# State-space layer followed by dilated-window attention with gated output projections

A Trainium2 kernel in Tile, and a series of changes to it. Each change is traced through the code, then its result is given.

The kernel runs a state-space layer and then an attention layer over 512 sequence tokens and 8 × 4 sample tokens, with most products split into high and low float32r parts. In the attention part, `units` lists generators (`attend`, `sample`, `combine`) that are started and resumed in steps, and `run` advances a filler generator between the steps. The filler computes query and gate projections in pairs by a seven-product Winograd scheme, 12 matmuls per block, and then the output projection. Query tiles live in the seven slots of tag `qp`, attention PSUM tiles in the five slots of tag `ss`, filler PSUM tiles in the three slots of tag `pj`, and large SBUF tiles in a 13-slot slab. Tile derives the semaphores from the order in which the code reads and writes each tile.

## The inputs

The reference program's inputs, by name, type and shape:

~~~text
x_prompt: float32 [1, 512, 1024]
x_sample: float32 [8, 4, 1024]
state_ssm: float32 [1, 8, 32, 64, 128]
state_conv: float32 [1, 8, 3, 3072]
cache_kv: float32 [8, 1024, 2, 8, 128]
a_norm: float32 [1, 1024]
a_w_in: float32 [1, 1024, 5152]
a_conv_w: float32 [1, 4, 3072]
a_conv_b: float32 [1, 3072]
a_dt_bias: float32 [1, 32]
a_A_log: float32 [1, 32]
a_D: float32 [1, 32]
a_gate_norm: float32 [1, 2048]
a_w_out: float32 [1, 2048, 1024]
rel_bias: float32 [32, 24]
kv_norm: float32 [1024]
w_kv: float32 [1024, 2048]
b_norm: float32 [1, 1024]
b_w_in: float32 [1, 1024, 4096]
b_w_out: float32 [1, 1024, 1024]
final_norm: float32 [1024]
~~~

## The kernel

This version passes the check below. Parts that the changes do not touch are left out, as marked.

~~~python
import math
from contextlib import ExitStack
import numpy as np
import concourse.bacc as bacc
import concourse.bass as bass
import concourse.tile as tile
from concourse import mybir
from concourse._compat import with_exitstack
from concourse.masks import make_identity
F32 = mybir.dt.float32
F32R = mybir.dt.float32r
AF = mybir.ActivationFunctionType
ALU = mybir.AluOpType
AX = mybir.AxisListType
D = 1024
SEQ = 512
NB = 8
TS = 4
T = SEQ + NB * TS
HA = 256
HB = T - HA
KD = D // 128
NH = 32
HP = 64
NG = 4
NST = 128
INNER = 2048
CONV = 3072
NCT = CONV // 128
ATH = 8
PAST = 1024
NU = 640
SK = NU + TS
V0N = 32 * 63
V1N = 160
VN = V0N + 2 * V1N
EPS = 1e-5
NEG = -1e30
SLAB = 13
Z_AT = {1: range(2, 4), 2: range(4, 6), 3: range(6, 16)}
IN_ORDER = []
# ... lines 42 to 44 left out
        IN_ORDER[3:3] = [("z", 0), ("z", 1)]
    IN_ORDER += [("z", _i) for _i in Z_AT.get(_g, ())]
OCN, SKIP = 2, 1
POOL_A = (0, 1, 2, 3)
POOL_B = (0, 1, 2)
PRO, OFF, PACE = 9, 8, (57, 62, 64, 44)
LA, FILL, SLOW = 2, (24, 20), 44
TH = T // 2
PE_ = SEQ - TH
def _bucket(dist):
    n = np.maximum(dist, 0)
    nf = np.maximum(n, 1).astype(np.float32)
    large = 16 + (np.log(nf / np.float32(16.0)) / np.float32(math.log(2048 / 16)) * np.float32(16.0)).astype(np.int32)
    return np.where(n < 16, n, np.minimum(large, 31))
def _one_hot(dist, valid):
    oh = np.zeros((33, dist.size), np.float32)
    d = np.where(valid, dist, 0).reshape(-1)
    v = valid.reshape(-1)
    col = np.arange(d.size)
    oh[_bucket(d)[v], col[v]] = 1.0
    oh[32, col[~v]] = 1.0
    return oh
def _union():
    low = np.arange(512)
    return np.concatenate([low[low % 16 < TS], np.arange(512, PAST)])
def _bias_one_hots():
# ... lines 71 to 75 left out
    i = 127 - np.arange(V1N)
    parts = [
        _one_hot(d0, (d0 >= 0) & (d0 <= 128)),
        _one_hot(4 * i, i >= 0),
# ... lines 80 to 83 left out
    for dil, nw in ((1, 128), (4, 128), (16, 128)):
        for t in range(TS):
            dd = PAST + t - pos
            smp.append(_one_hot(dd, (dd >= 0) & (dd % dil == 0) & (dd // dil <= nw)))
    return np.concatenate(parts, 1), np.stack(smp, 1)
def _consts():
    tri = (np.arange(128)[:, None] <= np.arange(128)[None, :]).astype(np.float32)
# ... lines 91 to 114 left out
):
# ... lines 116 to 118 left out
    def pin(ins):
        if pinned[0]:
            tc.keep_in_program_order(ins)
    hold = tc.keep_in_program_order
    def mm(*a, **k):
        pin(nc.tensor.matmul(*a, **k))
    def transpose(*a):
        pin(nc.tensor.transpose(*a))
    const = ctx.enter_context(tc.tile_pool(name="const", bufs=1))
    slab = ctx.enter_context(tc.tile_pool(name="slab", bufs=SLAB))
    wpool = ctx.enter_context(tc.tile_pool(name="wpool", bufs=2))
    psum = ctx.enter_context(tc.tile_pool(name="psum", bufs=1, space=bass.MemoryType.PSUM))
    dram = ctx.enter_context(tc.tile_pool(name="dram", bufs=1, space=bass.MemoryType.DRAM))
    def half(name, dt=F32, shape=(128, 4, T)):
        return slab.tile(list(shape), dt, name=name, tag="s")
    def pj(name, cols=512):
        return psum.tile([128, cols], F32, name=name, tag="pj", bufs=3)
    def pss(name, shape=(128, 512)):
        return psum.tile(list(shape), F32, name=name, tag="ss", bufs=5)
    def f32(ap):
        return ap.bitcast(F32)
# ... lines 140 to 142 left out
    gn = const.tile([128, 56], F32, name="gn")
    dma(gn, gains)
    g_a, g_gate, g_kv, g_b, g_f = gn[:, 0:8], gn[:, 8:24], gn[:, 24:32], gn[:, 32:40], gn[:, 40:48]
    ident = const.tile([128, 128], F32, name="ident")
    make_identity(nc, ident)
    ones = const.tile([128, 128], F32, name="ones")
    nc.vector.memset(ones, 1.0)
    inv = const.tile([128, 2], F32, name="inv")
# ... lines 151 to 153 left out
    epst = const.tile([128, 1], F32, name="epst")
    nc.vector.memset(epst, EPS)
    warm = const.tile([128, 1], F32, name="warm")
    nc.scalar.activation(warm, epst, AF.Sqrt)
    csts = const.tile([128, 166], F32, name="csts")
    nc.gpsimd.dma_start(csts, cst)
    tri, smask, sel, hls = csts[:, 0:128], csts[:, 128:144], csts[:, 144:160], csts[:, 160:166]
    def fetch_w(src):
        raw = wpool.tile([128, 8, 128], F32, name="wraw", bufs=3)
        dma(raw, src)
        return raw
    def split_w(raw, both=None, lo_eng=nc.vector, fixed=False):
        if both is None:
            hi = wpool.tile([128, 8, 128], F32R, name="whi", bufs=2)
            lo = wpool.tile([128, 8, 128], F32R, name="wlo", bufs=2)
# ... lines 169 to 176 left out
    def load_w(src, both=None, lo_eng=nc.vector):
        raw = fetch_w(src)
        with tc.high_priority():
            return split_w(raw, both, lo_eng)
    def hi_lo_rows(out, src, c, rows=128):
        nc.scalar.activation(out, src, AF.Copy, scale=hls[0:rows, c + 1:c + 2])
        nc.vector.scalar_tensor_tensor(out, src, hls[0:rows, c:c + 1], f32(out), op0=ALU.mult, op1=ALU.add)
    def thrice(dst, src):
        nc.gpsimd.tensor_copy(dst[:, :, 0:3 * TS].rearrange("p b (r c) -> p b r c", r=3),
                              src.rearrange("p (b c) -> p b c", c=TS)[:, :, None, :].to_broadcast([128, src.shape[1] // TS, 3, TS]))
# ... lines 187 to 200 left out
    def full(*a, **k):
        for _ in proj_steps(*a, **k):
            pass
    BLK = (0, 128, 256, 384, T - 128)
    def ms_add(ms, sq, inv, first, last):
        for b, c0 in enumerate(BLK):
            mm(ms[:, b:b + 1], sq[:, c0:c0 + 128], inv, start=first and b == 0, stop=last, skip_group_check=True)
    def rstd_of(ms):
        sd = const.tile([128, 5], F32, name="sd", bufs=2)
# ... lines 210 to 220 left out
        rs = const.tile([128, T], F32, name="rstd", tag="rstd", bufs=2)
# ... lines 222 to 224 left out
    def rstd_fin(ms, n, b0s, dg, scale=1.0, later=False, keep=lambda ins: ins):
        nb = len(b0s)
        sd = const.tile([128, 5], F32, name="sd", bufs=2)
# ... lines 228 to 233 left out
        def spread():
            rp = pss("rp")
            mm(rp[:, 0:n], ones, dg[:, 0:n], start=True, stop=True)
            return rp
        return spread if later else spread()
    h1d = dram.tile([128, KD, T], F32, name="h1d")
    bvd = dram.tile([8, 32, VN], F32, name="bvd")
    bsd = dram.tile([8, 3, TS, SK], F32, name="bsd")
    aed = dram.tile([2, 128, 128], F32, name="aed")
    sed0 = dram.tile([128, 2, 8], F32, name="sed0")
    sed = dram.tile([2, NH, 32], F32, name="sed")
    vnd = dram.tile([NB, TS, ATH, 128], F32, name="vnd")
    kvd = dram.tile([ATH, 128, T + SEQ], F32, name="kvd")
    def dap(t, off, ap):
        a = t[:]
        return bass.AP(tensor=a.tensor, offset=a.offset + off, ap=ap)
    actx = ExitStack()
    wk = actx.enter_context(tc.tile_pool(name="wk_a", bufs=2))
    ac = actx.enter_context(tc.tile_pool(name="ac", bufs=1))
    def tt(name, cols=T):
        return wk.tile([128, cols], F32, name=name, tag="t", bufs=4)
# ... lines 255 to 260 left out
    wd = wk.tile([128, 8, 32], F32, name="wd", bufs=1)
    dma(wd, w_dt)
    dcs = ac.tile([128, 2], F32, name="dcs")
# ... lines 264 to 267 left out
    cvp = ac.tile([128, NCT, 5], F32, name="cvp")
    dma(cvp, convp)
    scv = ac.tile([128, NCT, NB, 3], F32, name="scv")
    dma(scv, sconv)
    dsk = ac.tile([128, 16], F32, name="dsk")
    dma(dsk, dskip)
    cvo = ac.tile([128, NCT, 27], F32, name="cvo")
    sqx = [half("sqx0"), half("sqx1")]
    def by_row(t, c0):
        return t[:, c0:c0 + NB * TS].rearrange("p (b c) -> p b c", c=TS)
    def conv_in(ti, pa):
        cb = tt("cb", 3 + SEQ + NB * 7)
        cs = cb[:, 3 + SEQ:].rearrange("p (b c) -> p b c", c=7)
        nc.gpsimd.memset(cb[:, 0:3], 0.0)
        nc.gpsimd.tensor_copy(cs[:, :, 0:3], scv[:, ti])
        nc.scalar.copy(cb[:, 3:3 + HA], pa[:, 0:HA])
        return cb, cs
    def conv_in2(cbs, pb):
        cb, cs = cbs
        nc.scalar.copy(cb[:, 3 + HA:3 + SEQ], pb[:, 0:SEQ - HA])
        nc.scalar.copy(cs[:, :, 3:7], by_row(pb, SEQ - HA))
    first = [16, 20, 0]
    def part(t, k, c0, c1):
        return t[k // 4][:, k % 4, c0:c1]
    rs_x = const.tile([128, T], F32, name="rstd", tag="rstd", bufs=2)
    msx = [pss("msa"), pss("msb")]
    def x_sum(i, k, n, first_, last):
        c0, c1 = ((0, HA), (HA, T))[i]
        for kk in range(k, k + n):
            mm(msx[i][:, 0:c1 - c0], ones, part(sqx, kk, c0, c1), start=first_ and kk == k, stop=last and kk == k + n - 1)
    def x_rstd(i):
        c0, c1 = ((0, HA), (HA, T))[i]
        hold(nc.scalar.activation(rs_x[:, c0:c1], msx[i][:, 0:c1 - c0], AF.Sqrt, bias=epst, scale=1.0 / D))
    def x_inv(c0, c1):
        hold(nc.vector.reciprocal(rs_x[:, c0:c1], rs_x[:, c0:c1]))
    def x_mul(k, c0, c1):
        xk = part(x_t, k, c0, c1)
        hold(nc.vector.scalar_tensor_tensor(xk, xk, g_a[:, k:k + 1], rs_x[:, c0:c1], op0=ALU.mult, op1=ALU.mult))
    def x_high(k, c0, c1):
        hold(nc.scalar.activation(part(x_h, k, c0, c1), part(x_t, k, c0, c1), AF.Copy))
    def x_low(k, c0, c1):
        hold(nc.vector.tensor_tensor(part(x_l, k, c0, c1), part(x_t, k, c0, c1), f32(part(x_h, k, c0, c1)), op=ALU.subtract))
# ... lines 310 to 332 left out
    hi = wpool.tile([128, 8, 128], F32R, name="whi", bufs=2)
    lo = wpool.tile([128, 8, 128], F32R, name="wlo", bufs=2)
# ... lines 335 to 338 left out
    def square_b(k):
        hold(nc.scalar.activation(part(sqx, k, HA, T), part(x_t, k, HA, T), AF.Square))
# ... lines 341 to 375 left out
    tok = ac.tile([128, 6, 3, NH], F32, name="tok")
    dec = ac.tile([128, 12, NH], F32, name="dec")
    nega = ac.tile([128, 1], F32, name="nega")
    dp = [None]
    def dt_proj():
        dp[0] = pss("dp")
        for k in range(KD):
            for j in range(4):
                xk = x_t[k // 4][:, k % 4, :]
                o = dp[0][32 * j:32 * j + 32]
                mm(o[:, 0:128], wd[:, k, :], xk[:, 128 * j:128 * j + 128], start=k == 0, stop=False, skip_group_check=True)
                mm(o[:, 128:136], wd[:, k, :], xk[:, SEQ + 8 * j:SEQ + 8 * j + 8], start=False, stop=k == KD - 1,
                   skip_group_check=True)
# ... lines 389 to 423 left out
    def spread_decays():
        dx = pss("dx")
        mm(dx[:, 0:384], ones, dgs.rearrange("p a b -> p (a b)"), start=True, stop=True)
        dv = dx[:, 0:384].rearrange("p (r j h) -> p r j h", r=3, j=4)
        nc.scalar.copy(dec[:, 0:4], dv[:, 0])
        nc.scalar.copy(dec[:, 4:12].rearrange("p (j r) h -> p r j h", r=2), dv[:, 1:3])
# ... lines 430 to 444 left out
    def conv(ti, pa, pb, out):
        cbs = conv_in(ti, pa)
        conv_in2(cbs, pb)
        conv_out(ti, cbs, out)
# ... lines 449 to 462 left out
    def samp(a):
        v = a[:, SEQ + 3:SEQ + 4]
        return bass.AP(tensor=v.tensor, offset=v.offset, ap=[v.ap[0], [7, NB], [1, TS]])
    def bc(ap, n):
        return ap[:, :, None].to_broadcast([ap.shape[0], ap.shape[1], n])
    BT, CT = half("BT"), half("CT")
# ... lines 469 to 471 left out
    ssq = ac.tile([128, T], F32, name="ssq")
    def conv_dst(ti):
        if ti >= 16:
            return (BT if ti < 20 else CT)[:, ti % 4, :]
        if ti % 4 == 0:
            xs_t[ti // 4] = half("xs")
        return xs_t[ti // 4][:, ti % 4, :]
    def conv_tile(ti, w):
        pa, pb = pj("pa"), pj("pb")
        yield from proj_steps(pa, [w], x_h, x_l, 0, HA)
        yield from proj_steps(pb, [w], x_h, x_l, HA, T)
        conv(ti, pa[:, 0:HA], pb[:, 0:HB], conv_dst(ti))
    def z_part(g, i, th, p, c0, c1):
        p = p[:, 0:c1 - c0]
        nc.scalar.activation(th[:, c0:c1], p, AF.Tanh, scale=0.5)
        nc.vector.scalar_tensor_tensor(uz_t[g][:, i, c0:c1], th[:, c0:c1], 1.0, p, op0=ALU.add, op1=ALU.mult)
# ... lines 488 to 499 left out
    def gate_skip(g):
        v, xs = v_t[g], xs_t[g]
        for i in range(4):
            vi = v[:, i, :]
            nc.vector.scalar_tensor_tensor(vi, xs[:, i, :], dsk[:, 4 * g + i:4 * g + i + 1], vi, op0=ALU.mult, op1=ALU.add)
        v_done.add(g)
        for i in range(z_done.get(g, 0)):
            gate_mul_a(g, i)
# ... lines 508 to 518 left out
    def ssm_chunk(g, c):
# ... lines 520 to 525 left out
        m_t = wk.tile([128, 8, 128], F32, name="m", bufs=2)
# ... lines 527 to 537 left out
        bt = wk.tile([128, 128], F32, name="btok")
        nc.scalar.copy(bt, cbp[:, 128:256])
        xph = xp.rearrange("p a (h d) -> p (a h) d", d=HP)
        xdt = wk.tile([128, 8, HP], F32, name="xdt", tag="xd", bufs=3)
        nc.vector.tensor_tensor(xdt, xph, bc(tok[:, c, 1, hs], HP), op=ALU.mult)
        xdd = wk.tile([128, 8, HP], F32, name="xdd", tag="xd", bufs=3)
        nc.vector.tensor_tensor(xdd, xph, bc(tok[:, c, 2, hs], HP), op=ALU.mult)
        cbm = wk.tile([128, 128], F32, name="cbm")
# ... lines 546 to 548 left out
        if c:
            ea = wk.tile([128, 4, 128], F32, name="ea", bufs=1)
# ... lines 551 to 556 left out
        sn = wk.tile([128, 8, HP], F32, name="st")
# ... lines 558 to 578 left out
    def ssm_quad(g, q):
        xs, v, G = xs_t[g], v_t[g], grp[g]
        hs = slice(8 * g, 8 * g + 8)
        if q == 0:
            bp = wk.tile([128, 2, 4, 32], F32, name="bp", bufs=1)
            cp = wk.tile([128, 2, 4, 32], F32, name="cp", bufs=1)
# ... lines 585 to 589 left out
            as_ = wk.tile([128, 8, 32], F32, name="as", bufs=1)
            dma(as_, dap(sed, 8 * g * 32, [[0, 128], [32, 8], [1, 32]]))
            es = wk.tile([128, 4, 32], F32, name="es", bufs=1)
# ... lines 593 to 598 left out
        for jp in range(2):
            s_t.append(wk.tile([128, 2, 512], F32, name="s0", bufs=2))
            dma(s_t[jp], s0[g, :, 4 * q + 2 * jp:4 * q + 2 * jp + 2, :])
        xpd = wk.tile([128, 4, 4, 32], F32, name="xpd", bufs=1)
# ... lines 603 to 615 left out
        bt = wk.tile([128, 128], F32R, name="btr", bufs=1)
        hi_lo_rows(bt, cbp[:, 128:256], 0)
        cbm = wk.tile([128, 16], F32, name="cbs")
        with tc.high_priority():
            nc.vector.tensor_tensor(cbm, cbp[:, 0:16], smask, op=ALU.mult)
        yos = wk.tile([128, 512], F32, name="yos", bufs=1)
        nc.scalar.copy(yos, yo)
        xph = xp.rearrange("p a (h d) -> p (a h) d", d=HP)
        xdt = wk.tile([128, 8, HP], F32, name="xdt", tag="xd", bufs=3)
        with tc.high_priority():
            nc.vector.tensor_tensor(xdt, xph, bc(tok[:, 4 + q, 1, hs], HP), op=ALU.mult)
        xdd = wk.tile([128, 8, HP], F32, name="xdd", tag="xd", bufs=3)
        with tc.high_priority():
            nc.vector.tensor_tensor(xdd, xph, bc(tok[:, 4 + q, 2, hs], HP), op=ALU.mult)
        xr = wk.tile([128, 8, HP], F32R, name="xr", bufs=1)
        hi_lo_rows(xr, xdd, 2)
        ms = wk.tile([128, 8, 16], F32, name="ms")
# ... lines 633 to 648 left out
        tmp = wk.tile([128, 4, 4, TS], F32, name="ytmp")
# ... lines 650 to 653 left out
        def update(j):
            up = pss("up", (128, 8, HP))
            mm(up.rearrange("p a b -> p (a b)"), bt[32 * j:32 * j + 32, :],
               xr[32 * j:32 * j + 32].rearrange("p a b -> p (a b)"), start=True, stop=True)
            sv = s_t[j // 2][:, j % 2, :].rearrange("p (a b) -> p a b", b=HP)
            nc.vector.tensor_tensor(sv, up, sv, op=ALU.add)
            if j % 2:
                nc.scalar.dma_start(ssmS[g, :, 4 * q + j - 1:4 * q + j + 1, :], s_t[j // 2])
# ... lines 662 to 665 left out
    def v_split(g, i):
        gg = g_gate[:, 4 * g + i:4 * g + i + 1]
        if i == 0:
            v_h[g], v_l[g] = half("vh", F32R), half("vl", F32R)
        nc.scalar.activation(v_h[g][:, i, :], v_t[g][:, i, :], AF.Copy, scale=gg)
        nc.vector.scalar_tensor_tensor(v_l[g][:, i, :], v_t[g][:, i, :], gg, f32(v_h[g][:, i, :]),
                                       op0=ALU.mult, op1=ALU.subtract)
    v_h, v_l = [None] * 4, [None] * 4
    def filler_a():
        nxt = load_w(w_in[5])
        for i, (kind, t) in enumerate(IN_ORDER):
# ... lines 677 to 684 left out
            if kind == "z" and t in (13, 14):
                for j in range(4):
                    v_split(t - 13, j)
    def run(n):
        for _ in range(n):
            if next(fill, 0) == 0:
                return
# ... lines 692 to 736 left out
    wk = bctx.enter_context(tc.tile_pool(name="wk_b", bufs=2))
    h1 = [wk.tile([128, 4, T], F32, name=f"h1_{i}", bufs=1) for i in range(2)]
    def perm(ap, n):
        return ap.rearrange("p (n i r) -> p n r i", n=n, r=4)
    def blk(ap, n):
        return ap.rearrange("p (n r i) -> p n r i", n=n, r=4)
    h_h = [half("hh0", F32R), half("hh1", F32R)]
    h_l = [half("hl0", F32R), half("hl1", F32R)]
    hss = wk.tile([128, T], F32, name="hss", bufs=1)
    def h1_tile(m, pa, pb):
        xk = wk.tile([128, T], F32, name="xk", bufs=2)
# ... lines 748 to 760 left out
        sq = wk.tile([128, T], F32, name="sqb", bufs=2)
        nc.scalar.activation(sq, hm, AF.Square)
        (nc.gpsimd if m < KD - 1 else nc.vector).tensor_tensor(hss, hss, sq, op=ALU.add)
    def load_out(m):
        return [load_w(w_out[m, :, 0:8, :]), load_w(w_out[m, :, 8:16, :])]
    def bias_tables():
        rl = wk.tile([66, 384], F32, name="rl", tag="tv", bufs=2)
        relt = wk.tile([66, 384], F32R, name="relt", bufs=1)
# ... lines 769 to 772 left out
        def hot(t_, src):
            for i in range(2):
                nc.gpsimd.dma_start(t_[33 * i:33 * i + 33], src)
        def fetch(q):
            oh = wk.tile([66, 2 * SK], F32R, name="oh", tag="tb", bufs=2)
            if q < 2:
                oh = oh[:, 0:VN // 2]
                hot(oh, ohp[:, q * (VN // 2):(q + 1) * (VN // 2)])
            elif q < 8:
                oh = oh.rearrange("p (a b) -> p a b", a=2)
                hot(oh, ohs[:, 2 * q - 4:2 * q - 2, :])
            return oh
        nxt = fetch(0)
        yield
        for q in range(8):
            oh, nxt = nxt, fetch(q + 1)
            if q < 2:
                ov = wk.tile([128, VN // 2], F32, name="ov", tag="tv", bufs=2)
# ... lines 791 to 803 left out
            bsr = wk.tile([128, 2, SK], F32, name="bsr", tag="tv", bufs=2)
            g, t = divmod(2 * q - 4, TS)
            for i in range(2):
                b0, b1 = pss("bs0"), pss("bs1")
                mm(b0, relt[:, g, :], oh[:, i, 0:512], start=True, stop=True)
                mm(b1[:, 0:SK - 512], relt[:, g, :], oh[:, i, 512:SK], start=True, stop=True)
                nc.vector.tensor_copy(bsr[:, i, 0:512], b0)
                nc.scalar.copy(bsr[:, i, 512:SK], b1[:, 0:SK - 512])
                yield
            dma(bsd[:, g, t:t + 2, :], bsr.rearrange("(h a) t k -> h a t k", a=16)[:, 0])
# ... lines 814 to 816 left out
    for m in range(KD):
# ... lines 818 to 838 left out
            nxt = load_out(m + 1)
        full(pb, w, v_h, v_l, HA, T)
        h1_tile(m, pa, pb)
        next(tables, 0)
    vsn = wk.tile([32, ATH, 128], F32, name="vsn", bufs=1)
    def v_out(h, pa, pb):
        vt = wk.tile([128, T], F32, name="vt", tag="vt", bufs=2)
        nc.vector.tensor_tensor(vt[:, 0:HA], pa[:, 0:HA], rs_h[:, 0:HA], op=ALU.mult)
        nc.vector.tensor_tensor(vt[:, HA:T], pb[:, 0:HB], rs_h[:, HA:T], op=ALU.mult)
        dma(kvT[:, 8 + h, :], vt)
        yield
        vp = pss("vp", (128, 4, 128))
        vsp = pss("vsp")
        for n in range(4):
            transpose(vp[:, n, :], vt[:, 128 * n:128 * n + 128], ident)
        transpose(vsp[0:32, 0:128], vt[:, SEQ:T], ident)
        vb = wk.tile([128, 4, 128], F32, name="vb", tag="xk", bufs=2)
        nc.scalar.copy(vb, vp)
        dma(kvd[h, :, T:T + SEQ], vb.rearrange("p n d -> p (n d)"))
        nc.scalar.copy(vsn[:, h, :], vsp[0:32, 0:128])
    def k_out(h, pa, pb):
        kt = wk.tile([128, T], F32, name="kt", tag="vt", bufs=2)
        nc.vector.tensor_tensor(kt[:, 0:HA], pa[:, 0:HA], rs_h[:, 0:HA], op=ALU.mult)
        nc.vector.tensor_tensor(kt[:, HA:T], pb[:, 0:HB], rs_h[:, HA:T], op=ALU.mult)
        dma(kvT[:, h, :], kt)
        dma(kvd[h, :, 0:T], kt)
        yield
    order = [(v_out, h, 8 + h) for h in range(ATH)] + [(k_out, h, h) for h in range(ATH)]
    nxt = load_w(wkv[8])
    prev = iter(())
    for i, (f, h, wi) in enumerate(order):
# ... lines 870 to 881 left out
        if i == 1:
            full(pa, w, h_h, h_l, 0, HA, 0, 5)
            rs_h = rstd_of(ms)
            prev = v_out(0, *prev)
            next(prev)
            full(pa, w, h_h, h_l, 0, HA, 5)
        else:
            full(pa, w, h_h, h_l, 0, HA, 0, 5)
            next(prev, 0)
            full(pa, w, h_h, h_l, 0, HA, 5)
        if i + 1 < len(order):
            nxt = load_w(wkv[order[i + 1][2]])
        full(pb, w, h_h, h_l, HA, T, 0, 4)
        next(prev, 0)
        next(tables, 0)
        full(pb, w, h_h, h_l, HA, T, 4)
        if i == 1:
            next(prev, 0)
        prev = f(h, pa, pb)
        next(prev)
        next(tables, 0)
        if i == 8:
            dma(vnd[:].rearrange("b t h d -> (b t) h d"), vsn)
    quarters = [half(f"bq{j}", F32R) for j in range(7)]
    def bq(j, k):
        return quarters[j][:, k, 0:TH], quarters[j][:, k, TH:T]
    for k in range(4):
        b1, b2 = (wk.tile([128, T], F32, name="hb", bufs=2) for _ in range(2))
        for t_, kk in ((b1, k), (b2, k + 4)):
            nc.vector.scalar_tensor_tensor(t_, h1[kk // 4][:, kk % 4, :], g_b[:, kk:kk + 1], rs_h, op0=ALU.mult, op1=ALU.mult)
        ta, tb = (wk.tile([128, 2, TH], F32, name="bt", tag="sqb", bufs=2) for _ in range(2))
        b11, b12, b21, b22 = b1[:, 0:TH], b1[:, TH:T], b2[:, 0:TH], b2[:, TH:T]
        s1, s2, s3, s4 = ta[:, 0, :], ta[:, 1, :], tb[:, 0, :], tb[:, 1, :]
        nc.vector.tensor_tensor(s1, b12, b11, op=ALU.subtract)
# ... lines 916 to 926 left out
    wk = bctx.enter_context(tc.tile_pool(name="wk_d", bufs=2))
    y_t = [half("y0"), half("y1")]
    y_h, y_l = [None, None], [None, None]
    o_s = half("os", shape=(128, 2, ATH, 128))
    sums_ = half("sums").rearrange("p a b -> p (a b)")
    lse = wk.tile([128, 16], F32, name="lse", bufs=1)
    lsm = wk.tile([128, 16], F32, name="lsm", bufs=1)
    u_s = wk.tile([128, ATH, NB * TS], F32, name="us", bufs=1)
    y_s = wk.tile([128, ATH, NB * TS], F32, name="ys", bufs=1)
    qpad = [wk.tile([128, NB, 32], F32, name=f"qpad{i}", bufs=1) for i in range(3)]
    sbt = wk.tile([128, SK], F32, name="sbt", bufs=1)
    for t_ in qpad + [sbt]:
        nc.gpsimd.memset(t_, 0.0)
    scale = 1.0 / math.sqrt(128.0)
    qp_t, kv_t = {}, {}
    def fetch_kv(h):
        kv_t[h] = kv = half("kv")
        dma(kv[:, 0, :], kvd[h, :, 0:T])
        dma(kv[:, 1, 0:SEQ], kvd[h, :, T:T + SEQ])
        for n in range(4):
            dma(kv[32 * n:32 * n + 32, 2, 0:SEQ].rearrange("p (r d) -> p r d", r=4),
                dap(kvd, h * 128 * (T + SEQ) + T + 128 * n, [[T + SEQ, 32], [32 * (T + SEQ), 4], [1, 128]]))
    def samples(ap):
        return ap.rearrange("p (b t) -> p b t", t=TS)
    s2_, s3_, s4_ = (sums_[:, 512 * j:512 * j + 512].rearrange("p (a b) -> p a b", b=128) for j in range(3))
    u2, u3 = sums_[:, 1536:1536 + TH], sums_[:, 1536 + TH:1536 + 2 * TH]
    w_hi = [wpool.tile([128, 8, 128], F32R, name="whi", bufs=2) for _ in range(2)]
    w_lo = [wpool.tile([128, 8, 128], F32R, name="wlo", bufs=2) for _ in range(2)]
    def q_evac(t, half_, p, other=None, sign=1.0):
        h, g = t
        if t not in qp_t:
            qp_t[t] = wk.tile([128, SEQ], F32, name="qp", bufs=7)
        n = PE_ if half_ else TH
        qs = qpad[h % 3][:, :, TS * g:TS * g + TS]
        for o, c0, c1 in ((qp_t[t][:, TH * half_:TH * half_ + n], 0, n), (qs, n, TH))[0:1 + half_]:
            src = p[:, c0:c1]
            if c0:
                src = samples(src)
            if other is None:
                nc.scalar.activation(o, src, AF.Copy, scale=scale)
                continue
            add = other[:, c0:c1]
            nc.vector.scalar_tensor_tensor(o, src, sign * scale, samples(add) if c0 else add, op0=ALU.mult, op1=ALU.add)
    def gate_evac(t, half_, p, other=None, sign=1.0):
        h = t[0]
        spare = kv_t[max(kv_t)][:, 3, :]
        if other is None:
            c = p
        else:
            c = spare[:, 0:TH]
            nc.vector.scalar_tensor_tensor(c, p, sign, other, op0=ALU.mult, op1=ALU.add)
        th = spare[:, TH:T]
        nc.scalar.activation(th, c, AF.Tanh, scale=0.5)
        n = PE_ if half_ else TH
        yt = y_t[h // 4][:, h % 4, TH * half_:TH * half_ + n]
        u = yt if h == 7 else th[:, 0:n]
        nc.vector.scalar_tensor_tensor(u, th[:, 0:n], 1.0, c[:, 0:n], op0=ALU.add, op1=ALU.mult)
        if half_:
            nc.vector.scalar_tensor_tensor(u_s[:, h, :], th[:, n:TH], 1.0, c[:, n:TH], op0=ALU.add, op1=ALU.mult)
        if h == 7:
            gated.add((7, half_))
            return
        assert h in att_done
        nc.vector.scalar_tensor_tensor(yt, yt, 0.5, u, op0=ALU.mult, op1=ALU.mult)
        y_split(h, TH * half_, TH * half_ + n)
    gated, att_done = set(), set()
    def pair_filler():
        raws, src = {}, {}
        def fetch(p, i):
            if p < len(pairs):
                raws.setdefault(p, []).append(fetch_w(wb[pairs[p][1][i]]))
        def sums(p, step):
            if p >= len(pairs):
                return
            with tc.high_priority():
                ro = raws[p][0]
                if step == 0:
                    src[p] = [ro[:, 0:4], s2_, ro[:, 4:8], s3_, None, None, s4_]
                    rp = raws[p][1]
                    src[p][4:6] = rp[:, 0:4], rp[:, 4:8]
                    nc.vector.tensor_tensor(s3_, ro[:, 0:4], rp[:, 0:4], op=ALU.subtract)
                elif step == 1:
                    rp = raws[p][1]
                    nc.vector.tensor_tensor(rp[:, 0:4], rp[:, 0:4], rp[:, 4:8], op=ALU.add)
                    nc.vector.tensor_tensor(s2_, rp[:, 0:4], ro[:, 0:4], op=ALU.subtract)
                else:
                    nc.vector.tensor_tensor(s4_, ro[:, 4:8], s2_, op=ALU.subtract)
                    del raws[p]
        def place(b):
            i = b % 4
            return (t_[i // 2][:, 4 * (i % 2):4 * (i % 2) + 4] for t_ in (w_hi, w_lo))
        def nth(b):
            p, j = divmod(b, 7)
            return p, (0, 1, 2, 3, 4, 6, 5)[j] if p == len(pairs) - 1 else j
        def cast(b):
            p, j = nth(b)
            if p >= len(pairs):
                return
            hi, lo = place(b)
            with tc.high_priority():
                nc.scalar.activation(hi, src[p][j], AF.Copy)
                nc.vector.tensor_tensor(lo, src[p][j], f32(hi), op=ALU.subtract)
        def product(b, j, o, fresh, last):
            hi, lo = place(b)
            for k in range(4):
                ah, al = bq(j, k)
                mm(o, hi[:, k, :], ah, start=fresh and k == 0, stop=False, skip_group_check=True)
                yield
                mm(o, hi[:, k, :], al, start=False, stop=False, skip_group_check=True)
                yield
                mm(o, lo[:, k, :], ah, start=False, stop=k == 3, skip_group_check=True)
                yield
# ... lines 1039 to 1042 left out
        for b in range(3):
            cast(b)
        for p, (evac, _, ta, tb) in enumerate(pairs):
            sc = scale if evac is q_evac else 1.0
            last = p == len(pairs) - 1
            ps = {}
            for b in range(7 * p, 7 * p + 7):
                j = nth(b)[1]
                if j in (0, 2):
                    fetch(p + 1, j // 2)
                if j >= 4:
                    sums(p + 1, j - 4)
                cast(b + 3)
                key = (0, 1, 0, 2, 3, 4, 3)[j]
                if key not in ps:
                    ps[key] = pj("pab"[0:2] if key % 2 == 0 else "pb")[:, 0:TH]
                o = ps[key]
                yield from product(b, j, o, j not in (2, 6), True)
                with tc.high_priority():
                    if j == 0:
                        nc.scalar.activation(u2, o, AF.Copy, scale=sc)
                    elif j == 1:
                        nc.vector.scalar_tensor_tensor(u2, o, sc, u2, op0=ALU.mult, op1=ALU.add)
                    elif j == 2:
# ... lines 1067 to 1078 left out
    def split2(dh, dl, src):
        nc.scalar.activation(dh, src, AF.Copy)
        nc.vector.tensor_tensor(dl, src, f32(dh), op=ALU.subtract)
    late_split = []
    def y_split(h, c0, c1):
        i, k = h // 4, h % 4
        if y_h[i] is None:
            late_split.append((h, c0, c1))
            return
        split2(y_h[i][:, k, c0:c1], y_l[i][:, k, c0:c1], y_t[i][:, k, c0:c1])
    def y_alloc(i):
        y_h[i], y_l[i] = half("yh", F32R), half("yl", F32R)
        for a in [a for a in late_split if a[0] // 4 == i]:
            late_split.remove(a)
            y_split(*a)
    def bias_tile(h):
        bt = wk.tile([128, 512], F32, name="bt", bufs=2)
        for r in range(4):
            dma(bt[32 * r:32 * r + 32, 0:256].rearrange("p (a c) -> p a c", c=32),
                dap(bvd, h * 32 * VN + r * 8 * 63 + 31, [[VN - 1, 32], [63, 8], [1, 32]]))
            dma(bt[32 * r:32 * r + 32, 256:512].rearrange("p (a c) -> p a c", a=2),
                dap(bvd, h * 32 * VN + V0N + 31, [[VN - 1, 32], [V1N, 2], [1, 128]]))
        return bt
    def attend(h, n):
        bt, qp = bt_t[h], [qp_t[h, g] for g in range(3)]
        kv = kv_t[h]
        kt = kv[:, 0, :]
        vb, vr = (kv[:, i, 0:SEQ].rearrange("p (n d) -> p n d", n=4) for i in (1, 2))
        ktr = kt[:, 0:SEQ].rearrange("p (n r i) -> p r n i", n=4, r=4)
        bt12 = bt[:, 256:512].rearrange("p (a c) -> p a c", a=2)
        w = 32 * (n + 1)
        g0 = 128 if n == 0 else 256
        sp = pss("sp")
        k0 = max(0, n - 1) * 128
        for g in range(2):
            for r in range(4):
                mm(sp[32 * r:32 * r + 32, g0 + w * g:g0 + w * g + w],
                   qp[1 + g][:, 128 * n + 32 * r:128 * n + 32 * r + 32], ktr[:, r, 0:n + 1, :], start=True, stop=True)
        mm(sp[:, 0:g0], qp[0][:, 128 * n:128 * n + 128], kt[:, k0:128 * n + 128], start=True, stop=True)
        s_ = wk.tile([128, 512], F32, name="s", bufs=3)
        mx = wk.tile([128, 4], F32, name="mx", bufs=4)
        s12 = s_[:, g0:g0 + 2 * w].rearrange("p (a c) -> p a c", a=2)
        nc.vector.tensor_tensor_reduce(out=s12, in0=sp[:, g0:g0 + 2 * w].rearrange("p (a c) -> p a c", a=2),
                                       in1=bt12[:, :, 128 - w:128], scale=1.0, scalar=-3e38,
                                       op0=ALU.add, op1=ALU.max, accum_out=mx[:, 1:2])
        nc.vector.tensor_tensor_reduce(out=s_[:, 0:g0], in0=sp[:, 0:g0], in1=bt[:, 256 - g0:256], scale=1.0,
                                       scalar=-3e38, op0=ALU.add, op1=ALU.max, accum_out=mx[:, 0:1])
        nc.vector.tensor_scalar(mx[:, 2:3], mx[:, 0:1], mx[:, 1:2], -1.0, op0=ALU.max, op1=ALU.mult)
        nc.scalar.activation(s_[:, 0:g0 + 2 * w], s_[:, 0:g0 + 2 * w], AF.Exp, bias=mx[:, 2:3], accum_out=mx[:, 3:4])
        nc.vector.tensor_tensor(s12[:, 0, :], s12[:, 0, :], s12[:, 1, :], op=ALU.add)
# ... lines 1129 to 1135 left out
        pt = wk.tile([128, 3, 128], F32, name="pt", bufs=2)
# ... lines 1137 to 1143 left out
        for r in range(4):
            mm(pv[32 * r:32 * r + 32, :], pt[0:w, 2, 32 * r:32 * r + 32], vr[0:w, r, :],
               start=False, stop=True, skip_group_check=True)
        on = wk.tile([128, 128], F32, name="on", bufs=1)
        nc.scalar.activation(on, pv, AF.Copy, scale=mx[:, 3:4])
        yield
        if h not in op_t:
            op_t[h] = pss("op")
        op = op_t[h]
        transpose(op[:, 128 * n:128 * n + 128], on, ident)
        op_n[h] = op_n.get(h, 0) + 1
        yt = y_t[h // 4][:, h % 4, :]
        if h == 7 and op_n[h] % 2 == 0:
            c0 = HA if n > 1 else 0
            assert len(gated) == 2
            nc.vector.scalar_tensor_tensor(yt[:, c0:c0 + HA], op[:, c0:c0 + HA], 0.5, yt[:, c0:c0 + HA], op0=ALU.mult, op1=ALU.mult)
            y_split(h, c0, c0 + HA)
# ... lines 1161 to 1163 left out
    def sample_bias(h):
        for j in range(4):
            dma(sbt[32 * j:32 * j + 12, :], dap(bsd, h * 12 * SK, [[SK, 12], [1, SK]]))
    def sample(h, q):
        if q == 0:
            sample_bias(h)
        qs = qpad[h % 3]
        kt = kv_t[h][:, 0, :]
        s1, s2 = pss("s1"), pss("s2")
        kc = []
        for jp in range(2):
            kc.append(wk.tile([128, 2, NU], F32, name="kc", bufs=2))
            dma(kc[jp], ck[h, q, :, 2 * jp:2 * jp + 2, :])
        for o, c0, c1 in ((s1, 0, 512), (s2, 512, NU), (s2, NU, SK)):
            for j in range(4):
                b = 4 * q + j
                keys = kc[j // 2][:, j % 2, c0:c1] if c1 <= NU else kt[:, SEQ + TS * b:SEQ + TS * b + TS]
                mm(o[32 * j:32 * j + 32, c0 % 512:c0 % 512 + c1 - c0], qs[:, b, :], keys, start=True, stop=True)
        ss = wk.tile([128, SK], F32, name="ss", bufs=1)
        mx = wk.tile([128, 4], F32, name="mxs", bufs=2)
        i16 = 2 * h + q
        nc.vector.tensor_tensor_reduce(out=ss[:, 0:512], in0=s1, in1=sbt[:, 0:512], scale=1.0, scalar=-3e38,
                                       op0=ALU.add, op1=ALU.max, accum_out=mx[:, 0:1])
        nc.vector.tensor_tensor_reduce(out=ss[:, 512:SK], in0=s2[:, 0:SK - 512], in1=sbt[:, 512:SK], scale=1.0,
                                       scalar=-3e38, op0=ALU.add, op1=ALU.max, accum_out=mx[:, 1:2])
        nc.vector.tensor_scalar(mx[:, 2:3], mx[:, 0:1], mx[:, 1:2], -1.0, op0=ALU.max, op1=ALU.mult)
        nc.scalar.activation(ss, ss, AF.Exp, bias=mx[:, 2:3], accum_out=lsm[:, i16:i16 + 1])
        nc.gpsimd.tensor_copy(lse[:, i16:i16 + 1], mx[:, 2:3])
        nc.vector.reciprocal(mx[:, 3:4], lsm[:, i16:i16 + 1])
        vc = []
        for jp in range(2):
            vc.append(wk.tile([128, 2, 5, 128], F32, name="vc", bufs=2))
            dma(vc[jp], cv[h, q, :, 2 * jp:2 * jp + 2, :, :])
        yield
        vn = wk.tile([TS, 4, 128], F32, name="vn", bufs=1)
        dma(vn, dap(vnd, h * 128 + 4 * q * TS * ATH * 128, [[ATH * 128, TS], [TS * ATH * 128, 4], [1, 128]]))
        w1, w2 = pss("w1", (128, 4, 128)), pss("w2", (128, 2, 128))
        for i in range(5):
            transpose((w1[:, i, :] if i < 4 else w2[:, 0, :]), ss[:, 128 * i:128 * i + 128], ident)
        transpose(w2[0:TS, 1, :], ss[:, NU:SK], ident)
        wt = wk.tile([128, 6, 128], F32, name="wt", bufs=1)
        nc.scalar.copy(wt[:, 0:4, :], w1)
# ... lines 1206 to 1209 left out
        for i in range(6):
            for j in range(4):
# ... lines 1212 to 1214 left out
                else:
                    mm(so[rows, :], wt[0:TS, 5, rows], vn[:, j, :], start=False, stop=True, skip_group_check=True)
        nc.scalar.activation(o_s[:, q, h, :], so, AF.Copy, scale=mx[:, 3:4])
    def combine():
        nc.scalar.activation(lsm, lsm, AF.Ln)
        nc.vector.tensor_tensor(lse, lsm, lse, op=ALU.subtract)
# ... lines 1221 to 1229 left out
        def all_groups(a):
            return a[:, None, :, :].to_broadcast([16, 3, 4, TS])
        nc.vector.tensor_reduce(out=mxg, in_=lv, axis=AX.X, op=ALU.max)
        for g in range(3):
            nc.vector.tensor_tensor(lgv[:, g], lgv[:, g], mxg, op=ALU.subtract)
# ... lines 1235 to 1247 left out
        yield
        oc = pss("oc", (128, ATH, 2, 16))
        for h in range(ATH):
            for q in range(2):
                mm(oc[:, h, q, :], o_s[:, q, h, :], cm[:, 2 * h + q, :], start=True, stop=True)
                if q:
                    run(OCN)
        nc.scalar.copy(y_s, oc.rearrange("p h q c -> p h (q c)"))
        sample_y()
    def sample_y():
        if len(late_smp) == 1:
            nc.vector.scalar_tensor_tensor(y_s, y_s, 0.5, u_s, op0=ALU.mult, op1=ALU.mult)
            for i in range(2):
                split2(y_h[i][:, :, SEQ:T], y_l[i][:, :, SEQ:T], y_s[:, 4 * i:4 * i + 4, :])
        late_smp.append(1)
    op_t, op_n, bt_t, late_smp = {}, {}, {}, []
    qs_ = [(h, g) for h in range(ATH) for g in range(3)]
    pairs = [(q_evac, (3 * qs_[i][0] + qs_[i][1], 3 * qs_[i + 1][0] + qs_[i + 1][1]), qs_[i], qs_[i + 1])
             for i in range(0, 24, 2)]
    for at, ga, gb in ((8, 0, 1), (13, 2, 3), (14, 7, 5), (15, 4, 6)):
        pairs.insert(at, (gate_evac, (24 + ga, 24 + gb), (ga,), (gb,)))
    def filler():
        yield from pair_filler()
        yield from out_proj()
    def out_proj():
        h2 = [half("h2"), half("h2")]
# ... lines 1274 to 1279 left out
        def get(m):
            if m < KD and m not in wos:
                wos[m] = load_w(wo[m], half("wo", F32R, (128, 2, 8, 128)) if m < KD - 2 else None)
        def norm_sum(part, c0, c1):
# ... lines 1284 to 1291 left out
        def norm_mul(sums, part, c0, c1):
            ms, n, b0s = sums
            rs = rstd_fin(ms, n, b0s, dgs[part])
            for m in range(0, KD, 2):
                hm = h2[m // 4][:, m % 4:m % 4 + 2, c0:c1]
                nc.vector.tensor_tensor(hm, hm, rs[:, None, 0:n].to_broadcast([128, 2, n]), op=ALU.mult)
                dma(yT[:, m:m + 2, c0:c1], hm)
        get(0)
        parts = ((TH, T), (0, TH))
        for part, (c0, c1) in enumerate(parts):
            n = c1 - c0
            acc = accs[part]
            for m in range(KD):
                get(m + 1)
                p = pj("pa")
                yield from proj_steps(p, [wos[m]], y_h, y_l, c0, c1, order=(0, 1, 2, 3, 5, 7, 6, 4))
                if part and m == 0:
                    sums = norm_sum(0, *parts[0])
                if part and m == 1:
                    norm_mul(sums, 0, *parts[0])
                hm = h2[m // 4][:, m % 4, c0:c1]
                sq = acc if m == 0 else tmps[m % 2]
# ... lines 1314 to 1317 left out
                nc.scalar.activation(hm, hm, AF.Copy, scale=g_f[:, m:m + 1])
        norm_mul(norm_sum(1, *parts[1]), 1, *parts[1])
    ahead = [0]
    def run(n):
        m = min(n, ahead[0]) if n > OCN else 0
        ahead[0] -= m
        for _ in range(n - m):
            if next(fill, 0) == 0:
                return
    units = [(f, (h, i)) for h in range(ATH - 1) for f, i in
             ((attend, 0), (sample, 0), (attend, 1), (attend, 2), (sample, 1), (attend, 3))]
    units += [(sample, (7, 0)), (attend, (7, 2)), (sample, (7, 1)), (attend, (7, 3)), (combine, ()), (attend, (7, 0)), (attend, (7, 1))]
    fill = filler()
    fetch_kv(0)
    for _ in range(2 * 84):
        next(fill)
    fetch_kv(1)
    live = []
    for u in range(len(units) + LA + 2):
        i = u - LA
        if u == len(units) - 3 + SKIP:
            ahead[0] = ATH * OCN
        for j in (i - 2, i, i - 1):
            if 0 <= j < len(units):
                next(live[j], 0)
        if u < len(units):
            f, a = units[u]
            if f is attend and a[0] not in bt_t:
                bt_t[a[0]] = bias_tile(a[0])
            if f is attend and a[1] == 2 and 0 < a[0] < ATH - 1:
                fetch_kv(a[0] + 1)
            live.append(f(*a))
            next(live[u])
        run(FILL[u >= SLOW])
    run(10000)
    bctx.close()
_IN = ("xT", "w_in", "w_dt", "w_out", "wkv", "wb", "wo", "gains", "convp", "dconst", "dskip", "sconv", "s0", "ck", "cv",
       "rel", "ohp", "ohs", "cst", "seg")
_OUT = {
    "yT": (128, KD, T),
# ... lines 1358 to 1362 left out
def _pack(i):
    i = {k: np.asarray(v) for k, v in i.items()}
    def wtiles(w, k):
        n = w.shape[1] // 128
        return w.reshape(k, 128, n, 128).transpose(2, 1, 0, 3)
    def cols(v):
        return v.reshape(-1, 128).T
# ... lines 1370 to 1372 left out
    wb = wtiles(i["b_w_in"][0], KD)
    border = [8 * g + h for h in range(ATH) for g in range(3)] + list(range(24, 32))
    cache = i["cache_kv"][:, _union()]
    ck = cache[:, :, 0].reshape(2, 4, NU, ATH, 128).transpose(3, 0, 4, 1, 2)
    cv = cache[:, :, 1].reshape(2, 4, 5, 128, ATH, 128).transpose(4, 0, 3, 1, 2, 5)
    rel = np.concatenate([i["rel_bias"], np.full((1, 24), NEG, np.float32)], 0).reshape(33, 3, 8)
    rel = np.repeat(rel, 16, axis=2)
    ohp, ohs = _bias_one_hots()
    cst, seg = _consts()
    out = {
# ... lines 1383 to 1392 left out
        "dconst": np.tile(np.stack([i["a_dt_bias"][0], i["a_A_log"][0]], 1), (4, 1)),
# ... lines 1394 to 1426 left out
def kernel(**inputs):
# ... lines 1428 to 1430 left out
    ins = [nc.dram_tensor(k, arrays[k].shape, mybir.dt.from_np(arrays[k].dtype), kind="ExternalInput").ap() for k in _IN]
    outs = [nc.dram_tensor(k, s, F32, kind="ExternalOutput").ap() for k, s in _OUT.items()]
# ... lines 1433 to 1437 left out
~~~

## The check

Each version is built for the chip and then run in the instruction-level simulator with its race detector on. The run must end, and the outputs must be finite and agree with the reference within bounds. A version can fail by a data race (a PSUM bank conflict among them), a semaphore race, a deadlock, NaN or inf, wrong values, a read of memory that it has not written, or a refusal by the build. The simulator fills memory that was never written with NaN and refuses most reads of bytes that still belong to an earlier tile. Tile gives a tile its slot at its first write; tiles of one tag take their slots in the order in which the code first writes them, while other ready work may be reordered; a deadlock over slots is found when the kernel is built.

## Change 1, to the kernel above

~~~diff
--- before.py
+++ after.py
@@ -48,7 +48,7 @@
 POOL_A = (0, 1, 2, 3)
 POOL_B = (0, 1, 2)
 PRO, OFF, PACE = 9, 8, (57, 62, 64, 44)
-LA, FILL, SLOW = 2, (24, 20), 44
+LA, FA, FB = 2, 12, 12
 TH = T // 2
 PE_ = SEQ - TH
 def _bucket(dist):
@@ -842,7 +842,7 @@
         next(tables, 0)
     vsn = wk.tile([32, ATH, 128], F32, name="vsn", bufs=1)
     def v_out(h, pa, pb):
-        vt = wk.tile([128, T], F32, name="vt", tag="vt", bufs=2)
+        vt = wk.tile([128, T], F32, name="vt", tag="vt", bufs=4)
         nc.vector.tensor_tensor(vt[:, 0:HA], pa[:, 0:HA], rs_h[:, 0:HA], op=ALU.mult)
         nc.vector.tensor_tensor(vt[:, HA:T], pb[:, 0:HB], rs_h[:, HA:T], op=ALU.mult)
         dma(kvT[:, 8 + h, :], vt)
@@ -857,7 +857,7 @@
         dma(kvd[h, :, T:T + SEQ], vb.rearrange("p n d -> p (n d)"))
         nc.scalar.copy(vsn[:, h, :], vsp[0:32, 0:128])
     def k_out(h, pa, pb):
-        kt = wk.tile([128, T], F32, name="kt", tag="vt", bufs=2)
+        kt = wk.tile([128, T], F32, name="kt", tag="vt", bufs=4)
         nc.vector.tensor_tensor(kt[:, 0:HA], pa[:, 0:HA], rs_h[:, 0:HA], op=ALU.mult)
         nc.vector.tensor_tensor(kt[:, HA:T], pb[:, 0:HB], rs_h[:, HA:T], op=ALU.mult)
         dma(kvT[:, h, :], kt)
@@ -906,7 +906,7 @@
     def bq(j, k):
         return quarters[j][:, k, 0:TH], quarters[j][:, k, TH:T]
     for k in range(4):
-        b1, b2 = (wk.tile([128, T], F32, name="hb", bufs=2) for _ in range(2))
+        b1, b2 = (wk.tile([128, T], F32, name="hb", tag="vt", bufs=4) for _ in range(2))
         for t_, kk in ((b1, k), (b2, k + 4)):
             nc.vector.scalar_tensor_tensor(t_, h1[kk // 4][:, kk % 4, :], g_b[:, kk:kk + 1], rs_h, op0=ALU.mult, op1=ALU.mult)
         ta, tb = (wk.tile([128, 2, TH], F32, name="bt", tag="sqb", bufs=2) for _ in range(2))
@@ -1015,11 +1015,8 @@
         def place(b):
             i = b % 4
             return (t_[i // 2][:, 4 * (i % 2):4 * (i % 2) + 4] for t_ in (w_hi, w_lo))
-        def nth(b):
+        def cast(b):
             p, j = divmod(b, 7)
-            return p, (0, 1, 2, 3, 4, 6, 5)[j] if p == len(pairs) - 1 else j
-        def cast(b):
-            p, j = nth(b)
             if p >= len(pairs):
                 return
             hi, lo = place(b)
@@ -1046,18 +1043,17 @@
             sc = scale if evac is q_evac else 1.0
             last = p == len(pairs) - 1
             ps = {}
-            for b in range(7 * p, 7 * p + 7):
-                j = nth(b)[1]
+            for j in range(7):
                 if j in (0, 2):
                     fetch(p + 1, j // 2)
                 if j >= 4:
                     sums(p + 1, j - 4)
-                cast(b + 3)
+                cast(7 * p + j + 3)
                 key = (0, 1, 0, 2, 3, 4, 3)[j]
                 if key not in ps:
                     ps[key] = pj("pab"[0:2] if key % 2 == 0 else "pb")[:, 0:TH]
                 o = ps[key]
-                yield from product(b, j, o, j not in (2, 6), True)
+                yield from product(7 * p + j, j, o, j not in (2, 6), True)
                 with tc.high_priority():
                     if j == 0:
                         nc.scalar.activation(u2, o, AF.Copy, scale=sc)
@@ -1100,7 +1096,9 @@
                 dap(bvd, h * 32 * VN + V0N + 31, [[VN - 1, 32], [V1N, 2], [1, 128]]))
         return bt
     def attend(h, n):
-        bt, qp = bt_t[h], [qp_t[h, g] for g in range(3)]
+        if h not in op_t:
+            op_t[h] = pss("op")
+        op, bt, qp = op_t[h], bt_t[h], [qp_t[h, g] for g in range(3)]
         kv = kv_t[h]
         kt = kv[:, 0, :]
         vb, vr = (kv[:, i, 0:SEQ].rearrange("p (n d) -> p n d", n=4) for i in (1, 2))
@@ -1147,9 +1145,6 @@
         on = wk.tile([128, 128], F32, name="on", bufs=1)
         nc.scalar.activation(on, pv, AF.Copy, scale=mx[:, 3:4])
         yield
-        if h not in op_t:
-            op_t[h] = pss("op")
-        op = op_t[h]
         transpose(op[:, 128 * n:128 * n + 128], on, ident)
         op_n[h] = op_n.get(h, 0) + 1
         yt = y_t[h // 4][:, h % 4, :]
@@ -1169,6 +1164,8 @@
             sample_bias(h)
         qs = qpad[h % 3]
         kt = kv_t[h][:, 0, :]
+        vn = wk.tile([TS, 4, 128], F32, name="vn", bufs=1)
+        dma(vn, dap(vnd, h * 128 + 4 * q * TS * ATH * 128, [[ATH * 128, TS], [TS * ATH * 128, 4], [1, 128]]))
         s1, s2 = pss("s1"), pss("s2")
         kc = []
         for jp in range(2):
@@ -1195,8 +1192,6 @@
             vc.append(wk.tile([128, 2, 5, 128], F32, name="vc", bufs=2))
             dma(vc[jp], cv[h, q, :, 2 * jp:2 * jp + 2, :, :])
         yield
-        vn = wk.tile([TS, 4, 128], F32, name="vn", bufs=1)
-        dma(vn, dap(vnd, h * 128 + 4 * q * TS * ATH * 128, [[ATH * 128, TS], [TS * ATH * 128, 4], [1, 128]]))
         w1, w2 = pss("w1", (128, 4, 128)), pss("w2", (128, 2, 128))
         for i in range(5):
             transpose((w1[:, i, :] if i < 4 else w2[:, 0, :]), ss[:, 128 * i:128 * i + 128], ident)
@@ -1297,7 +1292,7 @@
                 nc.vector.tensor_tensor(hm, hm, rs[:, None, 0:n].to_broadcast([128, 2, n]), op=ALU.mult)
                 dma(yT[:, m:m + 2, c0:c1], hm)
         get(0)
-        parts = ((TH, T), (0, TH))
+        parts = ((HA, T), (0, HA))
         for part, (c0, c1) in enumerate(parts):
             n = c1 - c0
             acc = accs[part]
@@ -1326,20 +1321,21 @@
                 return
     units = [(f, (h, i)) for h in range(ATH - 1) for f, i in
              ((attend, 0), (sample, 0), (attend, 1), (attend, 2), (sample, 1), (attend, 3))]
-    units += [(sample, (7, 0)), (attend, (7, 2)), (sample, (7, 1)), (attend, (7, 3)), (combine, ()), (attend, (7, 0)), (attend, (7, 1))]
+    units += [(attend, (7, 2)), (sample, (7, 0)), (sample, (7, 1)), (attend, (7, 3)), (combine, ()), (attend, (7, 0)), (attend, (7, 1))]
     fill = filler()
     fetch_kv(0)
     for _ in range(2 * 84):
         next(fill)
     fetch_kv(1)
     live = []
-    for u in range(len(units) + LA + 2):
+    for u in range(len(units) + LA + 1):
         i = u - LA
         if u == len(units) - 3 + SKIP:
             ahead[0] = ATH * OCN
-        for j in (i - 2, i, i - 1):
-            if 0 <= j < len(units):
-                next(live[j], 0)
+        if i >= 1:
+            next(live[i - 1], 0)
+        if 0 <= i < len(units):
+            next(live[i], 0)
         if u < len(units):
             f, a = units[u]
             if f is attend and a[0] not in bt_t:
@@ -1348,7 +1344,10 @@
                 fetch_kv(a[0] + 1)
             live.append(f(*a))
             next(live[u])
-        run(FILL[u >= SLOW])
+        if 0 <= i < len(units):
+            run(FA)
+            next(live[i], 0)
+        run(FB)
     run(10000)
     bctx.close()
 _IN = ("xT", "w_in", "w_dt", "w_out", "wkv", "wb", "wo", "gains", "convp", "dconst", "dskip", "sconv", "s0", "ck", "cv",
~~~

This change splits each unit's filler into two runs of 12, reorders the head-7 units, moves the `vn` load and `op` allocation, merges `hb` into `vt`, and drops `nth`. Two things are to be checked: whether `q_evac` has written every `qp_t` tile before that head's `attend` reads it, and whether adjacent `sample` units share `ss`, `vn` and the five PSUM slots without a circular wait.

`product` yields 12 times and a pair has seven blocks, so a pair takes 84 fills. The prologue spends 168, `u` = 0 and 1 spend 12 each and `u` = 2 to 46 spend 24 each, so from `u` = 2 to 47 unit `u` starts after 144 + 24·u. Heads 0 and 6 are tightest. Half 1 of (0, 2) lands on fill 169; `attend` (0, 0), started at 168, reads only half 0, and `sample` (0, 0) starts at 180. (6, 2) is the first output of list position 11, fills 925 to 1008, and its half 1 lands on fill 1009, while `attend` (6, 0) starts at 1008. That unit reads columns 0:128, part of half 0, whose products end at fill 960; `sample` (6, 0) starts at 1032. Head 2 needs 421 and has 432; head 7 needs 1093 and has 1152. The seven `qp` slots suffice too: the closest write, (4, 1) on fill 565, comes after `attend` (2, 3), unit 17, the last reader of (2, 0), has started at 552.

`sample` (7, 1), unit 44, starts before unit 43 is resumed in `u` = 45. Its score matmuls use `qs`, `kc` and `kt`, so they fill `s1` and `s2` while `ss` and `vn` wait. Those two, head 7's `op` and unit 43's `w1` and `w2` make five. Unit 43's transposes release `ss`, VectorE then drains `s1` and `s2`, and unit 43's last matmuls release `vn`. Every wait ends.

Verdict: it passes the check.

Result: the version passed the check.

## Change 2, on top of change 1

~~~diff
--- before.py
+++ after.py
@@ -969,13 +969,12 @@
             nc.vector.scalar_tensor_tensor(o, src, sign * scale, samples(add) if c0 else add, op0=ALU.mult, op1=ALU.add)
     def gate_evac(t, half_, p, other=None, sign=1.0):
         h = t[0]
-        spare = kv_t[max(kv_t)][:, 3, :]
         if other is None:
             c = p
         else:
-            c = spare[:, 0:TH]
+            c = wk.tile([128, 512], F32, name="s", bufs=3)[:, 0:TH]
             nc.vector.scalar_tensor_tensor(c, p, sign, other, op0=ALU.mult, op1=ALU.add)
-        th = spare[:, TH:T]
+        th = wk.tile([128, 512], F32, name="s", bufs=3)[:, 0:TH]
         nc.scalar.activation(th, c, AF.Tanh, scale=0.5)
         n = PE_ if half_ else TH
         yt = y_t[h // 4][:, h % 4, TH * half_:TH * half_ + n]
@@ -1321,7 +1320,7 @@
                 return
     units = [(f, (h, i)) for h in range(ATH - 1) for f, i in
              ((attend, 0), (sample, 0), (attend, 1), (attend, 2), (sample, 1), (attend, 3))]
-    units += [(attend, (7, 2)), (sample, (7, 0)), (sample, (7, 1)), (attend, (7, 3)), (combine, ()), (attend, (7, 0)), (attend, (7, 1))]
+    units += [(sample, (7, 0)), (attend, (7, 2)), (sample, (7, 1)), (attend, (7, 3)), (combine, ()), (attend, (7, 0)), (attend, (7, 1))]
     fill = filler()
     fetch_kv(0)
     for _ in range(2 * 84):
~~~

This change makes `gate_evac` take `c` and `th` from the three-slot tag `s` instead of a `kv` tile's spare row, and puts `sample` (7, 0) before `attend` (7, 2). Two things are to be checked: whether `c`, `th` and the `s_` tiles of `attend` share three slots without a circular wait, and whether the reordered `sample` units get `ss`, `vn` and PSUM slots without one.

`attend` has consumed `s_` once `on` is written, before its last step, so by the second of three resumptions. Three neighbouring `units` hold at most two attends; with `c` that is three slots, and `th` may wait for the older attend. TensorE can go on: `c` has already read its PSUM tile, and the three `pj` slots run out only 36 fills after block 4, one and a half units, when that attend has been resumed twice. The last gate pair is read by `out_proj`. Sixteen pairs take 1344 fills; from `u` = 2 on, `u` starts after 144 + 24·u, except `u` = 48, as `combine` spends only in `u` = 48 the 16 that `ahead` withholds. So `out_proj` begins in `u` = 50, after the third resumption of `attend` (7, 0); only (7, 1) can still hold `s_`, and 1 + 2 = 3.

`sample` (7, 0) is unit 42 and (7, 1) unit 44. Unit 42's first resumption, in `u` = 44, transposes `ss` before unit 44 starts. Unit 44's scores do not need `vn`. Its `s1` and `s2`, unit 42's `w1` and `w2`, and `op` fit five slots.

Verdict: it passes the check.

Result: the version passed the check.

## Change 3, on top of change 1

~~~diff
--- before.py
+++ after.py
@@ -48,7 +48,7 @@
 POOL_A = (0, 1, 2, 3)
 POOL_B = (0, 1, 2)
 PRO, OFF, PACE = 9, 8, (57, 62, 64, 44)
-LA, FA, FB = 2, 12, 12
+LA, FA, FB = 2, 13, 12
 TH = T // 2
 PE_ = SEQ - TH
 def _bucket(dist):
@@ -1336,6 +1336,8 @@
             next(live[i - 1], 0)
         if 0 <= i < len(units):
             next(live[i], 0)
+            run(FA)
+            next(live[i], 0)
         if u < len(units):
             f, a = units[u]
             if f is attend and a[0] not in bt_t:
@@ -1344,9 +1346,6 @@
                 fetch_kv(a[0] + 1)
             live.append(f(*a))
             next(live[u])
-        if 0 <= i < len(units):
-            run(FA)
-            next(live[i], 0)
         run(FB)
     run(10000)
     bctx.close()
~~~

This change raises `FA` to 13 and moves that filler run and the second step of `live[i]` ahead of the start of unit `u`. Two things are to be checked: whether `sample_y` has written columns `SEQ:T` of `y_h` and `y_l` before `out_proj` multiplies them, and whether the new order of first writes lets the five PSUM slots of tag `ss` be released without a circular wait.

`out_proj` follows 16 pairs of 84 fills, so it meets `sample_y` only near fill 1345. Filler sums use tag `pj`; the `ss` tiles `sp`, `s1` and `s2` are drained by softmax work that needs no filler sum. Neither place decides.

Tag `qp` has seven slots. Unit 17 begins at 192 + 25·15 = 567 fills, and the moved `run(FA)` makes 580 before `attend` (2, 3) starts. Pair 6, fills 505 to 588, makes (4, 0) and (4, 1). `sums` forms Winograd's operands: block 4 enters half 1 of (4, 1) without block 6, yet both share PSUM key 3. So `q_evac` must read key 3 after fill 564, before block 6 adds at 577.

That write of (4, 1) needs a slot; three tiles of head 2, three of head 3 and (4, 0) hold all seven. (2, 0) is released by `attend` (2, 3)'s score matmuls, which `mm` and `pin` keep behind fill 577 in code order. Fill 577 waits for `q_evac`, `q_evac` for the slot, the slot for `attend` (2, 3), and that for fill 577. The build stops there, before any `y_h` read.

Verdict: it deadlocks.

Result: the version deadlocked.

~~~text
DeadlockException: Deadlock detected!
Tile qp_8650 (needed by I-8651, InstTensorScalarPtr from kernel.py::969) is waiting for a slot of tag 'qp' (without tag= or offset=, a tile's tag is its name) of pool 'wk_d' (bufs=7); all of that tag's slots are held by qp_7685, qp_7786, qp_7973, qp_8065, qp_8296, qp_8382, qp_8568.
Tile vn_8871 (needed by I-8872, InstDMACopy from kernel.py::1168) is waiting for a slot of tag 'vn' (without tag= or offset=, a tile's tag is its name) of pool 'wk_d' (bufs=1); all of that tag's slots are held by vn_8609.
Tile vc_8899 (needed by I-8900, InstDMACopy from kernel.py::1193) is waiting for a slot of tag 'vc' (without tag= or offset=, a tile's tag is its name) of pool 'wk_d' (bufs=2); all of that tag's slots are held by vc_8637, vc_8639.
[cut]
~~~
